# A change to a kernel

A Trainium2 kernel in raw Bass. Each change is traced through the code before it is run; then its result is given, and at the end why.

## The inputs

From the reference program:

~~~python
D_MODEL = 1024
BATCH = 1
SEQ = 1024
DEPTH = 1
CTX_LEN = 256
GRID_W = 64
EPS = 1e-6
N_MOD = 6
A_WIDTH = D_MODEL
A_GROUPS = 8
A_GROUP_DIM = A_WIDTH // A_GROUPS
A_CHUNK = 128
B_HEADS = 4
B_DK = D_MODEL // 2 // B_HEADS
B_DV = D_MODEL // B_HEADS
B_QK_WIDTH = B_HEADS * B_DK
B_V_WIDTH = B_HEADS * B_DV
GATE_RANK = 16
GATE_TEMP = 16.0
GLA_CHUNK = 64
D_FF = ((8 * D_MODEL // 3 + 255) // 256) * 256
IN_SIZES = (A_WIDTH, A_WIDTH, B_QK_WIDTH, B_QK_WIDTH, B_V_WIDTH, B_V_WIDTH,
            GATE_RANK, GATE_RANK, D_MODEL, D_MODEL)
_first_inputs = first_inputs
_narrow_inputs = first_inputs
LRU_WIDTH = D_MODEL
LRU_HEADS = 16
LRU_BLOCK = LRU_WIDTH // LRU_HEADS
CONV_WIDTH = 4
CONV_LEFT = 2
RGLRU_C = 8.0
N_DIR = 2
N_HEADS = 16
N_KV_HEADS = 4
HEAD_DIM = 64
GROUP = N_HEADS // N_KV_HEADS
WINDOW = 128
BLOCK = 128
D_FF_2 = ((8 * D_MODEL // 3 + 255) // 256) * 256
N_BRANCH = 2
Q_W = N_HEADS * HEAD_DIM
KV_W = N_KV_HEADS * HEAD_DIM
NEG_INF = -1e30
def setup_inputs(seed=0):
    out = dict(first_inputs(seed))
    for name, value in second_inputs(seed + 1).items():
        if name != "x":
            out[name + "_2"] = value
    return out
def setup_inputs(seed=0):
    import zlib
    import numpy as np
    out = dict(_drawn_inputs(seed))
    spreads = {}
    factors = {'b_alpha_f': 7.525,
     'b_alpha_b': 5.873,
     'b_gate_2': 33.739,
     'lru_ba_2': 61.502,
     'lru_bx_2': 42.102,
     'attn_sink_2': 8.0}
    for name, (base, spread) in spreads.items():
        noise = np.random.default_rng([zlib.crc32(name.encode()), seed]).standard_normal(out[name].shape)
        drawn = base * np.exp(spread * noise) if base else spread * noise
        out[name] = __import__('jax').numpy.asarray(drawn.astype(out[name].dtype))
    for name, factor in factors.items():
        out[name] = (out[name] * factor).astype(out[name].dtype)
    return out
~~~

## The kernel

This version passes the check below. Parts that the changes do not touch are left out, as marked.

~~~python
from contextlib import ExitStack
import numpy as np
import concourse.bass as bass
from concourse import mybir
F = mybir.dt.float32
R = mybir.dt.float32r
I32 = mybir.dt.int32
# ... lines 8 to 13 stand in the diff
EPS = 1e-6
NW = 4
NS = 2
NT = 4
# ... lines 18 to 23 stand in the diff
                continue
            if isinstance(t, list):
                self.wait(*t)
            elif self.seen.get(t[0], 0) < t[1]:
                self.seen[t[0]] = t[1]
                self.eng.wait_ge(self.sems(t[0]), t[1])
# ... lines 30 to 39 stand in the diff
        self.eng, self.n = eng, n
    def __call__(self, key, out, in_, *tokens):
        self.eng.wait(*tokens)
        self.n[key] = self.n.get(key, 0) + 16
        self.eng.eng.dma_start(out, in_).then_inc(self.eng.sems(key), 16)
        return (key, self.n[key])
def weight_order():
    order = [("al", 0)]
# ... lines 48 to 63 left out
    order = []
# ... lines 65 to 70 left out
def program(nc, D, out):
    top = ExitStack()
    with top:
# ... lines 74 to 78 left out
        PE, AC, DV, PO, SP = (Engine(n, e, sems) for n, e in (("pe", nc.tensor), ("ac", nc.scalar), ("dv", nc.vector), ("po", nc.gpsimd), ("sp", nc.sync)))
        dma = Dma(SP, {})
        dma_out = Dma(PO, dma.n)
        cnt = [0]
        def alloc(stack, shape, dt, name="t"):
            cnt[0] += 1
            return stack.enter_context(nc.sbuf_tensor(f"s_{name}{cnt[0]}", shape, dt))
        def A(shape, dt, name="t"):
            return alloc(top, shape, dt, name)
        def scratch(name, shape):
            return nc.dram_tensor("d_" + name, shape, F, kind="Internal").ap()
        XH = A([128, 8, T], R, "xh")
        XL = A([128, 8, T], R, "xl")
        WH = A([128, NW, 1024], R, "wh")
        WL = A([128, NW, 1024], R, "wl")
        WS = A([128, NS, 1024], F, "ws")
        RES = A([128, 8, T], F, "res")
        TMP = A([128, NT, 512], F, "tmp")
        ACC = A([128, T], F, "acc")
        RB = A([128, T], F, "rb")
        ident = A([128, 128], F, "ident")
        ones = A([128, 128], F, "ones")
        MOD = A([128, 48], F, "mod")
        MODC = A([128, 16], F, "modc")
        VEC = A([128, 240], F, "vec")
# ... lines 104 to 109 stand in the diff
        t_id = dma("ident", ident[:], D["ident"])
        t_ones = DV.do(lambda e: e.memset(ones[:], 1.0))
        t_eps = DV.do(lambda e: e.memset(eps[:], EPS))
        V = {}
        at = 0
        for name, n in VECTORS:
            V[name] = at
            at += n
# ... lines 118 to 128 stand in the diff
        def wload_to(n):
            while state["loaded"] < min(n, len(order)):
                i = state["loaded"]
                name, m = order[i]
                src = D["W" + name][m]
                cols = src.shape[1]
# ... lines 135 to 141 stand in the diff
                cols = D["W" + order[i][0]][order[i][1]].shape[1]
                hi, lo, src = WH[:, w, 0:cols], WL[:, w, 0:cols], WS[:, s, 0:cols]
                t1 = AC.do(lambda e: e.activation(hi, src, ACT.Copy), wload[i], wfree.get(i - NW))
                t2 = DV.do(lambda e: e.tensor_tensor(lo, src, hi.bitcast(F), ALU.subtract), wload[i], t1)
                wsplit[i] = [t1, t2]
                state["split"] += 1
        def wget(name, m):
            i = state["next"]
# ... lines 150 to 173 stand in the diff
                    w = i % NW
                    o = B[b][0:M, 0:n]
                    wh, wl = WH[:, w, k * M:(k + 1) * M], WL[:, w, k * M:(k + 1) * M]
                    if k == 0:
                        PE.wait(bfree[b], wsplit[i])
                    PE.quiet(lambda e: e.matmul(o, wh, xh, start=(k == 0), stop=False))
                    PE.quiet(lambda e: e.matmul(o, wh, xl, start=False, stop=False))
                    f = (lambda e: e.matmul(o, wl, xh, start=False, stop=(k == 7)))
                    if k < 7:
                        PE.quiet(f)
                    else:
                        out.append((b, PE.do(f)))
            return out
        def product(i, half, **kw):
            return products([i], half, **kw)[0]
        def split_to(hi, lo, src, *tokens):
            t1 = AC.do(lambda e: e.activation(hi, src, ACT.Copy), *tokens)
            t2 = DV.do(lambda e: e.tensor_tensor(lo, src, hi.bitcast(F), ALU.subtract), t1, *tokens)
            return [t1, t2]
        later = []
        def run_later():
            todo, later[:] = later[:], []
            for f in todo:
                f()
        written = {}
        ring = {"i": 0, "free": [None] * NT}
        def take():
            s = ring["i"] % NT
            ring["i"] += 1
            return s, ring["free"][s]
        def store(s, dst, src, name, *tokens):
            t = dma_out(f"so{s}", dst, src, *tokens)
            ring["free"][s] = t
# ... lines 207 to 240 stand in the diff
                    t2 = AC.do(lambda e: e.activation(h, q, ACT.Copy), t1, free)
                if todo:
                    todo()
                def todo(s=s, q=q, h=h, l=l, k=k, t2=t2):
                    if shift:
                        t3 = DV.do(lambda e: e.scalar_tensor_tensor(out=l, in0=q, scalar=shift(k), in1=h.bitcast(F), op0=ALU.add, op1=ALU.subtract), t2, free)
                    else:
                        t3 = DV.do(lambda e: e.tensor_tensor(l, q, h.bitcast(F), ALU.subtract), t2, free)
# ... lines 249 to 254 stand in the diff
        pc = ExitStack()
        CH = alloc(pc, [128, 8, TC], R, "ch")
        CL = alloc(pc, [128, 8, TC], R, "cl")
        p0 = ExitStack()
# ... lines 259 to 265 stand in the diff
        tad = [None, None]
        tx = [None] * 8
        tacc = [None, None]
        txc = dma("xc", XC[:], D["ctxT"])
        for k in range(8):
            t = dma(f"ad{k % 2}", AD[:, k % 2, :], D["ada"][k], tad[k % 2])
            tx[k] = dma(f"x{k}", RES[:, k, :], D["xT"][k])
# ... lines 273 to 278 left out
        tc_ = None
        for k in range(8):
            s, fr = take()
            q, x = TMP[:, s, 0:TC], XC[:, k, :]
            if k == 0:
                tc_ = AC.do(lambda e: e.activation(RB[:, 0:TC], x, ACT.Square), txc)
            else:
                t1 = AC.do(lambda e: e.activation(q, x, ACT.Square), txc, fr)
                tc_ = DV.do(lambda e: e.tensor_tensor(RB[:, 0:TC], RB[:, 0:TC], q, ALU.add), t1, tc_)
# ... lines 288 to 302 left out
        bada = VEC[:, V["b_ada"]:V["b_ada"] + 16]
        t_m1 = DV.do(lambda e: e.tensor_tensor(MOD[:, 0:16], mp[:, 0, :], bada, ALU.add), t, t_vec)
        t_m2 = DV.do(lambda e: e.tensor_tensor(MODC[:, 0:16], mp[:, 1, :], bada, ALU.add))
        bfree[0] = t_m2
# ... lines 307 to 325 stand in the diff
        dV = scratch("v", [10, 128, 1024])
        dVm = scratch("vm", [8, 128, 1024])
        dU = scratch("u", [8, 128, T])
# ... lines 329 to 334 left out
        banks["use"] = [0, 1, 2]
        def parts(ctx):
            p = [(TC, 0, 512, (XH, XL), None), (TC + 512, 1, 512, (XH, XL), None)]
# ... lines 338 to 343 stand in the diff
        LG = alloc(p1, [128, 2, 2, 512], F, "lg")
        cmask = alloc(p1, [128, 512], F, "cmask")
        cb = alloc(p1, [128, 1024], F, "cb")
        aw = alloc(p1, [128, 1024], F, "aw")
        t_wal = dma("wal", WA0[:], D["walpha"])
        t_cm = dma("cmask", cmask[:], D["cmask"])
        t_cb = dma("cb", cb[:], D["crow"])
        t_cb = AC.do(lambda e: e.activation(cb[:, :], cb[:, :], ACT.Silu), t_cb)
        t1 = AC.do(lambda e: e.activation(WAL[:, :, :], WA0[:, :, :], ACT.Copy), t_wal)
# ... lines 353 to 369 left out
        def project(name, m, ctx, put):
            i = wget(name, m)
            for col, h, n, X, tok in parts(ctx):
                b, t = product(i, h, X=X, n=n, tok=tok)
                run_later()
                put(m, col, n, B[b][:, 0:n], b, t)
                yield
            wdone(i, t)
        def put_plain(dst, name, off, scale=1.0):
            def put(m, col, n, ps, b, t):
                s, fr = take()
                o = TMP[:, s, 0:n]
                t2 = AC.do(lambda e: e.activation(o, ps, ACT.Copy, scale=scale), t, fr)
                bfree[b] = t2
                store(s, dst[m][:, col - off:col - off + n], o, (name, m), t2)
            return put
        def put_turned(dst, name, off, tbank):
            def put(m, col, n, ps, b, t):
                q = vf["i"] % 4
                vf["i"] += 1
                o = VF[q][:, 0:n]
                t2 = AC.do(lambda e: e.activation(o, ps, ACT.Copy), t, vf["free"][q])
                bfree[b] = t2
                def go():
                    vf["free"][q] = turned(o, n, col - off, m, dst, name, t2, tbank)
                later.append(go)
            return put
        def run(g):
            for _ in g:
                pass
        def beside(fill, work, rate, due=0.0):
            for _ in fill:
                due += rate
                while due >= 1:
                    due -= 1
                    next(work, 0)
                yield
# ... lines 407 to 429 stand in the diff
            for d in range(2):
                for h in range(4):
                    for col, n, ta in tal:
# ... lines 433 to 437 left out
                        bias = vec("b_al", 4 * d + h)
                        g0, g1 = LG[:, q, 0, 0:n], LG[:, q, 1, 0:n]
                        ps = B[b][:, 0:n]
# ... lines 441 to 443 left out
                        t3 = AC.do(lambda e: e.activation(g0, g0, ACT.Exp, scale=-1.0), t1)
# ... lines 445 to 465 left out
        def side():
            a, b = decays(), mods()
            for _ in range(60):
                next(a, 0)
                next(b, 0)
                yield
        run(beside(projections(), side(), 1))
        run_later()
# ... lines 474 to 479 stand in the diff
        TB, AB, KB, VB = 2, 3, 4, 5
        OB = [6, 7]
        gb, gk, gq = S2([128, 4, 128], F, "gb"), S2([128, 4, 128], F, "gk"), S2([128, 4, 128], F, "gq")
        gv = S2([128, 1024], F, "gv")
        ee_, ki_, ks_, kT_ = (S2([128, 4, 128], F, "e"), S2([128, 4, 128], F, "ki"), S2([128, 4, 128], F, "ks"), S2([128, 4, 128], F, "kt"))
        att = S2([128, 4, 128], F, "att")
# ... lines 486 to 494 left out
        def gla(d, pair, ctx):
            col = pair * 128
            fr = g_free[d]
            b, k, q, v, ee, ki, ks, kT, EB, EP = (x[d] for x in (gb, gk, gq, gv, ee_, ki_, ks_, kT_, EB_, EP_))
            tb = dma(f"gb{d}", b[:], dB[d][:, :, col:col + 128].rearrange("h p t -> p h t"), written[f"b{d}"], fr.get("b"))
# ... lines 500 to 611 left out
        def fill(names):
            table = {"v": (dVm, "vm"), "u": (dU, "u"), "r": (dR, "r"), "ga": (dGA, "ga"), "gb": (dGB, "gb")}
            for n in names:
                dst, key = table[n]
                put = put_turned(dst, key, TC, TB) if n == "v" else put_plain(dst, key, TC)
                for m in range(8):
                    yield from project(n, m, False, put)
        run(beside(fill(["v", "u", "r"]), in_turn(direction(0), direction(1), 2), 102 / 48))
# ... lines 620 to 625 stand in the diff
        lg = S3([128, 2, 1024], F, "lng")
        bs = S3([128, 1024], F, "bs")
        wsp = S3([128, 1024], F, "wsp")
# ... lines 629 to 635 left out
        def mlp():
# ... lines 637 to 706 left out
            for half in range(2):
                for m in range(8):
                    q = j % 3
                    j += 1
                    tu = dma(f"ld{q}", ld[:, q, :], dR[m][:, half * 512:half * 512 + 512], written[("r", m)], ldf[q])
# ... lines 712 to 719 left out
                    tg = AC.do(lambda e: e.activation(ld[:, q, :], ld[:, q, :], ACT.Silu), tu)
                    s, fr = take()
                    o = TMP[:, s, :]
                    t1 = DV.do(lambda e: e.scalar_tensor_tensor(out=o, in0=B[bk][:, :], scalar=vec("gn", m), in1=ld[:, q, :], op0=ALU.mult, op1=ALU.mult), t, tg, fr)
                    bfree[bk] = t1
                    ldf[q] = t1
                    store(s, dBo[m][:, half * 512:half * 512 + 512], o, ("bo", m), t1)
                    yield
            mt["oT"] = t
        run(beside(fill(["ga", "gb"]), mlp(), 56 / 30))
# ... lines 730 to 735 stand in the diff
        FH = alloc(p4, [128, 4, T], R, "fh")
        FL = alloc(p4, [128, 4, T], R, "fl")
        lqs = {"i": 0, "free": [None] * NQ}
        def fetch(src, name, *tokens):
# ... lines 740 to 753 left out
        def pairs(name, after, then=None):
            for p in range(4):
                ws = [wget(name, 2 * p), wget(name, 2 * p + 1)]
# ... lines 757 to 767 left out
        def gated(gate, key, add, toks):
            def after(m, h, b, t):
                q, tl = fetch(gate[m][:, h * 512:h * 512 + 512], key)
                y = RES[:, m, h * 512:h * 512 + 512]
                g = lq[:, q, :]
                ts = AC.do(lambda e: e.activation(g, g, ACT.Sigmoid), tl)
                if not add:
                    t1 = DV.do(lambda e: e.tensor_tensor(y, B[b][:, :], g, ALU.mult), t, ts, mt["oT"])
                    bfree[b] = t1
                else:
                    t0 = DV.do(lambda e: e.tensor_tensor(g, B[b][:, :], g, ALU.mult), t, ts)
                    bfree[b] = t0
                    t1 = DV.do(lambda e: e.tensor_tensor(y, y, g, ALU.add), t0)
                lqs["free"][q] = t1
                toks[(m, h)] = t1
# ... lines 783 to 794 left out
        def residual(gain, xsrc, key, tr, tacc):
            def after(m, h, b, t):
                q, tl = fetch(xsrc[m][:, h * 512:h * 512 + 512], key)
                y = RES[:, m, h * 512:h * 512 + 512]
                t1 = DV.do(lambda e: e.scalar_tensor_tensor(out=y, in0=B[b][:, :], scalar=gain(m), in1=lq[:, q, :], op0=ALU.mult, op1=ALU.add), t, tl, ygone.get((m, h)))
# ... lines 800 to 847 stand in the diff
                ws = [wget(two, t) for t in g]
                for h in range(2):
                    for m in range(8):
                        b = bank()
                        o = B[b][:, :]
                        for x, (i, tt) in enumerate(zip(ws, g)):
# ... lines 854 to 859 left out
                            if x < 1:
                                PE.quiet(f)
                            else:
                                t = PE.do(f)
                        y = RES[:, m, h * 512:h * 512 + 512]
# ... lines 865 to 927 stand in the diff
        dZ1 = scratch("z1", [8, 128, T])
        dM = scratch("mg", [8, 128, T])
        dQ2 = scratch("q2", [8, 128, T])
# ... lines 931 to 936 stand in the diff
        Rg = [RES[:, 2, :], RES[:, 3, :]]
        Ig = [RES[:, 4, :], RES[:, 5, :]]
        UP = S5([128, T + 3], F, "up")
        UH = S5([128, T], R, "uh")
        UL = S5([128, T], R, "ul")
        GL = S5([128, T], F, "gl")
        Z0 = S5([128, T], F, "z0")
        BD = S5([128, 512], F, "bd")
# ... lines 945 to 951 left out
        t1 = AC.do(lambda e: e.activation(s1, lam, ACT.Abs))
        t1 = AC.do(lambda e: e.activation(s1, s1, ACT.Exp, scale=-1.0), t1)
        t1 = AC.do(lambda e: e.activation(s1, s1, ACT.Ln, bias=ones[:, 0:1]), t1)
        t2 = DV.do(lambda e: e.tensor_scalar(s2, lam, -1.0, 0.0, ALU.mult, ALU.max))
        t2 = DV.do(lambda e: e.tensor_tensor(s2, s2, s1, ALU.add), t1, t2)
        t_spl = DV.do(lambda e: e.tensor_scalar(SPL[:, :], s2, -8.0, None, ALU.mult), t2)
# ... lines 958 to 964 stand in the diff
        def conv(m):
            UC = UCs[m % 2]
            tu = dma("up", UP[:, 2:T + 2], dU2[m], written[("u2", m)], fr.get("UP"), t_up)
            tb = dma("bd", BD[:], D["lruw"][m], fr.get("BD"))
# ... lines 969 to 981 left out
        def lru_tile(m):
            UC = UCs[m % 2]
            tuc, tbs, tsp = cv[m]
            tg = dma("gl", GL[:], dG2[m], written[("g2", m)], fr.get("GL"))
# ... lines 986 to 1051 left out
        def lru():
            yield from conv(0)
            yield
            for m in range(8):
# ... lines 1056 to 1062 left out
                while live:
                    live = next(front, 0) is None
                    live2 = next(back, 0) is None
# ... lines 1066 to 1084 stand in the diff
                yield from project("g2", m, False, pg)
                yield from project("z0", m, False, pz0)
            for m in range(2):
                yield from project("k2", m, False, put_plain(dK2, "k2", TC))
            for m in range(2):
                yield from project("v2", m, False, put_turned(dV2, "v2", TC, 2))
            for m in range(4):
                yield from project("q2", m, False, put_plain(dQ2, "q2", TC, scale=0.125))
            for m in range(4):
                yield from project("z1", m, False, put_tanh)
        vf["free"] = [xtok[0][7] + xtok[1][7]] * 4
        run(beside(fill_b(), lru(), 80 / 64))
# ... lines 1097 to 1102 stand in the diff
        K2 = S6([128, 2, T], R, "k2")
        QS = [S6([128, 4, 128], R, "qs") for _ in range(3)]
        PT = [S6([128, 4, 3, 128], F, "pt") for _ in range(2)]
        PR = [RES[:, 0:2, :].rearrange("p a t -> p (a t)")[:, 0:1536].rearrange("p (h s) -> p h s", h=4), S6([128, 4, 384], F, "pr"), S6([128, 4, 384], F, "pr")]
        Vt = RES[:, 3:6, :].rearrange("p a t -> p (a t)").rearrange("p (c q f) -> p c q f", c=8, q=2)
        QD = [ACC[:, 0:512].rearrange("p (h t) -> p h t", h=4), ACC[:, 512:1024].rearrange("p (h t) -> p h t", h=4),
              RB[:, 0:512].rearrange("p (h t) -> p h t", h=4)]
        KD = [RES[:, 7, :], RES[:, 2, :]]
# ... lines 1111 to 1118 left out
        one = {}
        units = [(pair, blk, kv) for pair in range(2) for blk in range(8) for kv in range(2)]
        def key_load(pair, x):
            src = dK2[pair][64 * x:64 * x + 64, :]
# ... lines 1123 to 1276 left out
        for q in range(2):
            for x in range(2):
                tV.append(dma(f"vt{q}{x}", Vt[:, :, q, 128 * x:128 * x + 64], dV2[:, :, 128 * q + 64 * x:128 * q + 64 * x + 64].rearrange("c p f -> p c f"), written["v2"], t_v0))
        one["sb"] = 0
        run(beside(fill_c(), attention(), 1, -1))
# ... lines 1282 to 1287 stand in the diff
        FL = alloc(p4, [128, 4, T], R, "fl")
        lqs["free"] = [None] * NQ
        banks["use"] = list(range(8))
        for h in range(2):
            load_split(dY, "y", h, pe_now())
# ... lines 1293 to 1307 stand in the diff
        p4.close()
VECTORS = [("b_ada", 48), ("n1", 8), ("n2", 8), ("b_al", 8), ("gn", 8), ("nm2", 8), ("lam", 16), ("lba", 16), ("lbx", 16),
           ("cw", 32), ("cb", 8), ("bg", 16), ("sink", 16), ("nf2", 8), ("nfin", 8), ("fin1", 8)]
assert sum(n for _, n in VECTORS) <= 240
def layout(x, c, ctx, c_ctx, w_ada, b_ada, norm1_g, w_in, ln_v_g, ln_v_b, w_spatial, b_spatial,
# ... lines 1313 to 1324 left out
    D = {}
# ... lines 1326 to 1363 left out
    bg = b_gate_2[0].reshape(2, 1024)[:, perm]
# ... lines 1365 to 1396 left out
~~~

## The check

Each version is built for the chip and then run in the instruction-level simulator with its race detector on. The run must end, and the outputs must be finite and agree with the reference within bounds. A version can fail by a data race, a semaphore race, a deadlock, NaN or inf, wrong values, a read of memory that it has not written, or a refusal by the build. The simulator fills memory that was never written with NaN and refuses most reads of bytes that still belong to an earlier tile. The race detector takes semaphore waits and drains, with what follows from them, as order. Queue order serves between TensorE's matmuls and transposes, except in the row-tile case below; on another engine it does not order a compute instruction's write after an earlier compute instruction's read, whatever the distance. It also counts as data races, when nothing orders them, two engines on one PSUM bank and 32-partition quadrant, reads included; two matmuls from different row tiles of one tiling mode into one bank and quadrant; and two Pool instructions in which different Q7 cores both read or both write the same 16 partitions, the cores being counted from each operand's start partition. A wait on an engine's compute instruction covers its earlier compute instructions. Most reads of SBUF or PSUM bytes last written under another tensor's name are refused, padding included.

## Change 1, to the kernel above

~~~diff
--- before.py
+++ after.py
@@ -8,6 +8,7 @@
 ALU = mybir.AluOpType
 ACT = mybir.ActivationFunctionType
 AX = mybir.AxisListType
+MARKS = []
 T = 1024
 TC = 256
 NF = 22
@@ -18,6 +19,7 @@
 class Engine:
     def __init__(self, name, eng, sems):
         self.name, self.eng, self.sems, self.n, self.seen = name, eng, sems, 0, {}
+        self.cnt = 0
     def wait(self, *tokens):
         for t in tokens:
             if t is None:
@@ -30,10 +32,12 @@
     def do(self, fn, *tokens):
         self.wait(*tokens)
         self.n += 1
+        self.cnt += 1
         fn(self.eng).then_inc(self.sems(self.name), 1)
         return (self.name, self.n)
     def quiet(self, fn, *tokens):
         self.wait(*tokens)
+        self.cnt += 1
         fn(self.eng)
 class Dma:
     def __init__(self, eng, n):
@@ -104,6 +108,9 @@
         GS = A([128, 24], F, "gs")
         eps = A([128, 1], F, "eps")
         BG2 = A([128, 8], F, "bg2")
+        RC = A([128, 2, 4], F, "rc")
+        R12 = A([128, 2, 4], F, "r12")
+        FN = A([128, 8], F, "fn")
         B = [top.enter_context(nc.psum_tensor(f"p_{i}", [128, 512], F)) for i in range(8)]
         bfree = [None] * 8
         t_vec = dma("vec", VEC[:], D["vec"])
@@ -118,11 +125,16 @@
         t_bg2 = DV.do(lambda e: e.tensor_scalar(BG2[:, :], VEC[:, V["bg"] + 8:V["bg"] + 16], 0.5, None, ALU.mult), t_vec)
         def vec(name, m):
             return VEC[:, V[name] + m:V[name] + m + 1]
+        def mark(name):
+            MARKS.append((name, PE.cnt))
+        def so_far(skip=()):
+            t = [(e.name, e.n) for e in (PE, AC, DV, PO) if e.n]
+            return t + [(k, v) for k, v in dma.n.items() if not k.startswith(("ws",) + tuple(skip))]
+        def join(tokens):
+            for e in (AC, DV, PO, SP):
+                e.wait(tokens)
         def barrier(skip=()):
-            t = [(e.name, e.n) for e in (PE, AC, DV) if e.n]
-            t += [(k, v) for k, v in dma.n.items() if not k.startswith(("ws",) + tuple(skip))]
-            for e in (AC, DV, SP):
-                e.wait(t)
+            join(so_far(skip))
         order = weight_order()
         wsplit, wfree, wload = {}, {}, {}
         state = {"next": 0, "loaded": 0, "split": 0}
@@ -135,7 +147,7 @@
                 wload[i] = dma(f"ws{i % NS}", WS[:, i % NS, 0:cols], src, wsplit.get(i - NS))
                 state["loaded"] += 1
         def wsplit_to(n):
-            while state["split"] < min(n, len(order)):
+            while state["split"] < min(n, len(order)) and (state["split"] < NW or state["split"] - NW in wfree):
                 i = state["split"]
                 wload_to(i + 1)
                 s, w = i % NS, i % NW
@@ -150,24 +162,30 @@
             assert order[i] == (name, m), (order[i], name, m)
             state["next"] += 1
             wsplit_to(i + 3)
-            wload_to(i + 5)
+            wload_to(state["split"] + NS)
+            assert i in wsplit
             return i
         def wdone(i, token):
             wfree[i] = token
+            wsplit_to(state["next"] + 2)
         banks = {"use": [0, 1, 2], "n": 0}
         def bank():
             b = banks["use"][banks["n"] % len(banks["use"])]
             banks["n"] += 1
             return b
         xtok = [[None] * 8, [None] * 8]
-        def products(ws, half, M=128, X=None, n=512, tok=None, mid=None):
+        defer = {}
+        def products(ws, half, M=128, X=None, n=512, tok=None, mids=None):
             H, L = X or (XH, XL)
             tok = tok or xtok[half]
             bs = [bank() for _ in ws]
+            mids = dict(mids or {}, **{})
+            mids.update(defer)
+            defer.clear()
             out = []
             for k in range(8):
-                if k == 5 and mid:
-                    mid()
+                if k in mids:
+                    mids[k]()
                 PE.wait(tok[k])
                 xh, xl = H[:, k, half * n:half * n + n], L[:, k, half * n:half * n + n]
                 for b, i in zip(bs, ws):
@@ -207,34 +225,63 @@
             for key in {name, name[0] if isinstance(name, tuple) else name}:
                 written.setdefault(key, []).append(t)
             return t
-        def square_sum(x, c, n, first, tx, tacc):
-            a = ACC[:, c:c + n]
+        def square_sum(x, c, n, first, tx, tacc, eng=None, acc=None, scale=1.0):
+            a = (acc if acc is not None else ACC)[:, c:c + n]
             if first:
-                return AC.do(lambda e: e.activation(a, x, ACT.Square), tx, tacc)
+                return AC.do(lambda e: e.activation(a, x, ACT.Square, scale=scale), tx, tacc)
             s, fr = take()
             q = TMP[:, s, 0:n]
-            t1 = AC.do(lambda e: e.activation(q, x, ACT.Square), tx, fr)
-            t2 = DV.do(lambda e: e.tensor_tensor(a, a, q, ALU.add), t1, tacc)
+            t1 = AC.do(lambda e: e.activation(q, x, ACT.Square, scale=scale), tx, fr)
+            t2 = (eng or DV).do(lambda e: e.tensor_tensor(a, a, q, ALU.add), t1, tacc)
             ring["free"][s] = t2
             return t2
-        def rms_sum(c, n, tacc):
+        rc = {"i": 0, "free": [None, None]}
+        def rms_cols(c, n, tacc, acc=None):
+            a = acc if acc is not None else ACC
             b = bank()
-            t = PE.do(lambda e: e.matmul(B[b][:, 0:n], ones[:], ACC[:, c:c + n], start=True, stop=True), bfree[b], tacc, t_ones)
+            for j in range(n // 128):
+                f = (lambda e: e.matmul(B[b][:, j:j + 1], a[:, c + 128 * j:c + 128 * j + 128], ones[:, 0:1], start=True, stop=True))
+                if j < n // 128 - 1:
+                    PE.quiet(f, bfree[b], tacc, t_ones)
+                else:
+                    t = PE.do(f, bfree[b], tacc, t_ones)
             return b, t
-        def rms_scale(c, n, bt, trb):
+        def root(r, ps, t, *more):
+            t1 = AC.do(lambda e: e.activation(r, ps, ACT.Sqrt, bias=eps[:, 0:1], scale=1.0 / 1024), t, t_eps, *more)
+            return t1, DV.do(lambda e: e.reciprocal(r, r), t1)
+        def diagonal(r, n, t):
+            s, fr = take()
+            m = n // 128
+            o = TMP[:, s, 0:n].rearrange("p (c t) -> p c t", c=m)
+            return s, DV.do(lambda e: e.tensor_tensor(o, ident[:, :].rearrange("p (o t) -> p o t", o=1).to_broadcast([128, m, 128]),
+                                                      r.rearrange("p (c o) -> p c o", o=1).to_broadcast([128, m, 128]), ALU.mult), t, t_id, fr)
+        def spread(st, n):
+            s, t = st
+            b = bank()
+            t2 = PE.do(lambda e: e.matmul(B[b][:, 0:n], ones[:], TMP[:, s, 0:n], start=True, stop=True), t, bfree[b])
+            ring["free"][s] = t2
+            return b, t2
+        def rms_scale(bt, n):
             b, t = bt
-            r = RB[:, c:c + n]
-            t2 = AC.do(lambda e: e.activation(r, B[b][:, 0:n], ACT.Sqrt, bias=eps[:, 0:1], scale=1.0 / 1024), t, t_eps, trb)
-            bfree[b] = t2
-            return DV.do(lambda e: e.reciprocal(r, r), t2)
-        def norm_tiles(src, c, n, trb, scale, shift, H, L, ready, free):
+            q = rc["i"] % 2
+            rc["i"] += 1
+            r = RC[:, q, 0:n // 128]
+            t1, t2 = root(r, B[b][:, 0:n // 128], t, rc["free"][q])
+            bfree[b] = t1
+            st = diagonal(r, n, t2)
+            rc["free"][q] = st[1]
+            return st
+        def norm_tiles(src, c, n, bt, scale, shift, H, L, ready, free, tg=None, hooks=None):
             outs, todo = [], None
-            r = RB[:, c:c + n]
+            b, trb = bt
+            r = B[b][:, 0:n]
             for k in range(8):
+                if hooks and k in hooks:
+                    hooks[k]()
                 s, fr = take()
                 q, x = TMP[:, s, 0:n], src[:, k, c:c + n]
                 h, l = H[:, k, c:c + n], L[:, k, c:c + n]
-                t1 = DV.do(lambda e: e.scalar_tensor_tensor(out=q, in0=x, scalar=scale(k), in1=r, op0=ALU.mult, op1=ALU.mult), trb, ready[k], fr)
+                t1 = DV.do(lambda e: e.scalar_tensor_tensor(out=q, in0=x, scalar=scale(k), in1=r, op0=ALU.mult, op1=ALU.mult), trb, tg, ready[k], fr)
                 if shift:
                     t2 = AC.do(lambda e: e.activation(h, q, ACT.Identity, bias=shift(k)), t1, free)
                 else:
@@ -249,6 +296,7 @@
                     ring["free"][s] = [t2, t3]
                     outs.append([t2, t3])
             todo()
+            bfree[b] = t1
             return outs
         def pe_now():
             return ("pe", PE.n)
@@ -259,7 +307,7 @@
         sc2 = alloc(p0, [128, 8, 2], F, "sc2")
         AD = alloc(p0, [128, 2, 2048], F, "ad")
         XC = alloc(p0, [128, 8, TC], F, "xc")
-        mrow = WS[0:2, :, :].rearrange("p s n -> p (s n)")
+        mrow = alloc(p0, [2, 2048], F, "mrow")
         t_cc = dma("cc", sc2[:], D["cc"])
         t_sc = AC.do(lambda e: e.activation(sc2[:, :, :], sc2[:, :, :], ACT.Silu), t_cc)
         banks["use"] = [4, 5, 6, 7]
@@ -307,19 +355,16 @@
         n1 = VEC[:, V["n1"]:V["n1"] + 8]
         t_g1 = DV.do(lambda e: e.scalar_tensor_tensor(out=GS[:, 0:8], in0=MOD[:, 8:16], scalar=1.0, in1=n1, op0=ALU.add, op1=ALU.mult), t_m1)
         t_g2 = DV.do(lambda e: e.scalar_tensor_tensor(out=GS[:, 8:16], in0=MODC[:, 8:16], scalar=1.0, in1=n1, op0=ALU.add, op1=ALU.mult), t_m2)
-        b = bank()
-        t = PE.do(lambda e: e.matmul(B[b][:, 0:TC], ones[:], RB[:, 0:TC], start=True, stop=True), tc_, t_ones)
-        trc = rms_scale(0, TC, (b, t), t)
-        bt = [rms_sum(512 * h, 512, tacc[h]) for h in range(2)]
-        ctok = norm_tiles(XC, 0, TC, [trc, t_g2], lambda k: GS[:, 8 + k:9 + k], lambda k: MODC[:, k:k + 1], CH, CL, [txc] * 8, None)
+        wsplit_to(NW)
+        st = [rms_scale(rms_cols(0, TC, tc_, RB), TC)]
         for h in range(2):
-            trb = rms_scale(512 * h, 512, bt[h], ctok[7] if h == 0 else None)
-            xtok[h] = norm_tiles(RES, 512 * h, 512, [trb, t_g1], lambda k: GS[:, k:k + 1], lambda k: MOD[:, k:k + 1], XH, XL, tx, None)
-        wload[-1] = t_m2
-        barrier(("vec", "ident"))
-        wsplit_to(2)
-        wload_to(3)
-        p0.close()
+            st.append(rms_scale(rms_cols(512 * h, 512, tacc[h]), 512))
+        ctok = norm_tiles(XC, 0, TC, spread(st[0], TC), lambda k: GS[:, 8 + k:9 + k], lambda k: MODC[:, k:k + 1], CH, CL, [txc] * 8, None, t_g2)
+        norm1 = lambda h: norm_tiles(RES, 512 * h, 512, spread(st[1 + h], 512), lambda k: GS[:, k:k + 1], lambda k: MOD[:, k:k + 1], XH, XL, tx, None, t_g1)
+        xtok[0] = norm1(0)
+        free0 = so_far(("vec", "ident"))
+        xtok[1] = norm1(1)
+        mark("proj")
         dB = [scratch("bf", [4, 128, T + TC]), scratch("bb", [4, 128, T + TC])]
         dK = scratch("k", [4, 128, T + TC])
         dQ = scratch("q", [4, 128, T])
@@ -338,6 +383,8 @@
             if ctx:
                 p = [(0, 0, 256, (CH, CL), ctok)] + p
             return p
+        p0.close()
+        join(free0)
         AL = alloc(p1, [128, T + TC], R, "al")
         WAL = alloc(p1, [128, 2, 512], R, "wal")
         WA0 = alloc(p1, [128, 2, 512], F, "wa0")
@@ -407,23 +454,29 @@
             for _ in work:
                 yield
         def projections():
-            for m in range(4):
-                yield from project("k", m, True, put_plain(dK, "k", 0))
+            yield from project("k", 3, True, putk)
             for m in range(8):
                 yield from project("vv", m, True, put_turned(dV, "v", 0, 3))
             for m in range(4):
                 yield from project("q", m, False, put_plain(dQ, "q", TC, scale=float(128 ** -0.5)))
-        i = wget("al", 0)
+        banks["use"] = list(range(8))
+        ws = [wget("al", 0)] + [wget("k", m) for m in range(3)]
         tal = []
+        putk = put_plain(dK, "k", 0)
         for col, h, n, X, tok in parts(True):
-            b, t = product(i, h, X=X, n=n, tok=tok)
+            r = products(ws, h, X=X, n=n, tok=tok)
+            b, t = r[0]
             o = AL[:, col:col + n]
             t2 = AC.do(lambda e: e.activation(o, B[b][:, 0:n], ACT.Copy), t)
             lo = AL[32:64, col:col + n]
             t3 = DV.do(lambda e: e.tensor_tensor(lo, B[b][32:64, 0:n], lo.bitcast(F), ALU.subtract), t2)
             bfree[b] = t3
             tal.append((col, n, [t2, t3]))
-        wdone(i, t)
+            for m in range(3):
+                putk(m, col, n, B[r[1 + m][0]][:, 0:n], *r[1 + m])
+        for i in ws:
+            wdone(i, r[-1][1])
+        banks["use"] = [0, 1, 2]
         def decays():
             tlg = [None, None]
             j = 0
@@ -474,6 +527,7 @@
         barrier(("st", "so"))
         p1.close()
         pc.close()
+        mark("gla")
         p2 = ExitStack()
         S2 = lambda shape, dt, name="t": [alloc(p2, shape, dt, name) for _ in range(2)]
         banks["use"] = [0, 1]
@@ -620,6 +674,7 @@
         run_later()
         barrier(("st", "so"))
         p2.close()
+        mark("mlp")
         p3 = ExitStack()
         S3 = lambda shape, dt, name="t": alloc(p3, shape, dt, name)
         vn = S3([128, 4, 1024], F, "vn")
@@ -730,6 +785,7 @@
         run_later()
         barrier(("st", "so"))
         p3.close()
+        mark("branches")
         p4 = ExitStack()
         NQ = 4
         lq = alloc(p4, [128, NQ, 512], F, "lq")
@@ -800,48 +856,38 @@
                 bfree[b] = t1
                 lqs["free"][q] = t1
                 tr[(m, h)] = t1
-                tacc[h] = square_sum(y, 512 * h, 512, m == 0, t1, tacc[h])
+                tacc[h] = square_sum(y, 512 * h, 512, m == 0, t1, tacc[h], eng=PO)
             return after
-        def normed(scale, shift, tr, tacc):
-            def then(h, t):
-                bt = rms_sum(512 * h, 512, tacc[h]) if h else None
-                if h == 0:
-                    pend["mid"] = lambda: pend.update(bt=rms_sum(0, 512, tacc[0]), done=None)
-                    pend["fin"] = lambda: finish(0, pend["bt"], t)
-                else:
-                    finish(1, bt, t)
-            def finish(h, bt, t):
-                trb = rms_scale(512 * h, 512, bt, None)
-                xtok[h] = norm_tiles(RES, 512 * h, 512, trb, scale, shift, XH, XL, [tr[(k, h)] for k in range(8)], t)
-            return then
-        pend = {}
         def pairs_normed(name, after, scale, shift, tr, tacc):
+            st = {}
+            def norm(h, free, hooks=None):
+                xtok[h] = norm_tiles(RES, 512 * h, 512, spread(st[h], 512), scale, shift, XH, XL, [tr[(k, h)] for k in range(8)], free, hooks=hooks)
+            def sums(h):
+                st[h] = rms_scale(rms_cols(512 * h, 512, tacc[h]), 512)
             for p in range(4):
                 ws = [wget(name, 2 * p), wget(name, 2 * p + 1)]
                 for h in range(2):
-                    mid = None
-                    if p == 3 and h == 1:
-                        mid = lambda: pend.update(bt=rms_sum(0, 512, tacc[0]))
-                    r = products(ws, h, mid=mid)
-                    if mid:
-                        first_half(scale, shift, tr, t0)
-                    for x, (b, t) in enumerate(r):
-                        after(2 * p + x, h, b, t)
+                    last = p == 3 and h == 1
+                    r = products(ws, h, mids={4: lambda: sums(0)} if last else None)
+                    def rest():
+                        for x, (b, t) in enumerate(r):
+                            after(2 * p + x, h, b, t)
+                    if last:
+                        norm(0, t0, {3: rest})
+                    else:
+                        rest()
                     if h == 0:
-                        t0 = t
+                        t0 = r[1][1]
                 for i in ws:
-                    wdone(i, t)
-            second_half(scale, shift, tr, tacc, t)
-        def first_half(scale, shift, tr, t):
-            trb = rms_scale(0, 512, pend["bt"], None)
-            xtok[0] = norm_tiles(RES, 0, 512, trb, scale, shift, XH, XL, [tr[(k, 0)] for k in range(8)], t)
-        def second_half(scale, shift, tr, tacc, t):
-            trb = rms_scale(512, 512, rms_sum(512, 512, tacc[1]), None)
-            xtok[1] = norm_tiles(RES, 512, 512, trb, scale, shift, XH, XL, [tr[(k, 1)] for k in range(8)], t)
+                    wdone(i, r[1][1])
+            t1 = r[1][1]
+            defer[3] = lambda: sums(1)
+            defer[6] = lambda: norm(1, t1)
+        mark("wo")
         tr, tacc = {}, [None, None]
         pairs_normed("wo", residual(lambda m: MOD[:, 16 + m:17 + m], D["xT"], None, tr, tacc),
                      lambda k: GS[:, 16 + k:17 + k], lambda k: MOD[:, 24 + k:25 + k], tr, tacc)
-        def ffn(one, two, gate_first, gain, tr, tacc, mid_last):
+        def ffn(one, two, gate_first, gain, tr, tacc, mid_last, sums):
             ffree = [None] * 4
             ftok = {}
             def second(g, last):
@@ -865,63 +911,85 @@
                         tr[(m, h)] = DV.do(lambda e: e.scalar_tensor_tensor(out=y, in0=B[b][:, :], scalar=gain(m), in1=y, op0=ALU.mult, op1=ALU.add), t, tr.get((m, h)))
                         bfree[b] = tr[(m, h)]
                         if last:
-                            tacc[h] = square_sum(y, 512 * h, 512, m == 0, tr[(m, h)], tacc[h])
-                            if h == 1 and m == 2:
-                                mid_last()
+                            sums(m, h, y)
+                            if h == 1 and m in mid_last:
+                                mid_last[m]()
                 for i in ws:
                     wdone(i, t)
                 for tt in g:
                     ffree[tt % 4] = t
+            def first(tt, ws, h):
+                s = tt % 4
+                r = products(ws, h)
+                (bg, tg), (bu, tu) = r if gate_first else r[::-1]
+                q, fr = take()
+                y = TMP[:, q, :]
+                t2 = AC.do(lambda e: e.activation(y, B[bg][:, :], ACT.Silu), tg, fr)
+                t3 = DV.do(lambda e: e.tensor_tensor(y, B[bu][:, :], y, ALU.mult), tu, t2)
+                bfree[bg], bfree[bu] = t2, t3
+                ftok[(tt, h)] = split_to(FH[:, s, h * 512:h * 512 + 512], FL[:, s, h * 512:h * 512 + 512], y, t3, ffree[s])
+                ring["free"][q] = ftok[(tt, h)]
+                ffn_x[h] = r[1][1]
             for gi, g in enumerate(GROUPS):
-                for tt in g:
-                    ws = [wget(one, tt), wget(one, NF + tt)]
-                    s = tt % 4
+                if gi == 0:
+                    ws = {tt: [wget(one, tt), wget(one, NF + tt)] for tt in g}
                     for h in range(2):
-                        r = products(ws, h)
-                        (bg, tg), (bu, tu) = r if gate_first else r[::-1]
-                        q, fr = take()
-                        y = TMP[:, q, :]
-                        t2 = AC.do(lambda e: e.activation(y, B[bg][:, :], ACT.Silu), tg, fr)
-                        t3 = DV.do(lambda e: e.tensor_tensor(y, B[bu][:, :], y, ALU.mult), tu, t2)
-                        bfree[bg], bfree[bu] = t2, t3
-                        ftok[(tt, h)] = split_to(FH[:, s, h * 512:h * 512 + 512], FL[:, s, h * 512:h * 512 + 512], y, t3, ffree[s])
-                        ring["free"][q] = ftok[(tt, h)]
-                    for i in ws:
-                        wdone(i, r[1][1])
-                    ffn_x["last"] = r[1][1]
+                        for tt in g:
+                            first(tt, ws[tt], h)
+                    for tt in g:
+                        for i in ws[tt]:
+                            wdone(i, ffn_x[1])
+                else:
+                    for tt in g:
+                        ws = [wget(one, tt), wget(one, NF + tt)]
+                        for h in range(2):
+                            first(tt, ws, h)
+                        for i in ws:
+                            wdone(i, ffn_x[1])
                 if gi:
                     second(GROUPS[gi - 1], False)
             second(GROUPS[-1], True)
         ffn_x = {}
+        mark("ffn1")
         dX = scratch("x2", [8, 128, T])
         xst = {}
         tacc = [None, None]
         tfin = {}
-        def between(h):
+        t_fn = DV.do(lambda e: e.tensor_tensor(FN[:, :], VEC[:, V["fin1"]:V["fin1"] + 8], VEC[:, V["nm2"]:V["nm2"] + 8], ALU.mult), t_vec)
+        tacc2 = [None, None]
+        two = {}
+        def sums1(m, h, y):
+            tacc2[h] = square_sum(y, 512 * h, 512, m == 0, tr[(m, h)], tacc2[h], acc=RB, scale=vec("fin1", m))
+            tacc[h] = square_sum(y, 512 * h, 512, m == 0, tr[(m, h)], tacc[h], eng=PO)
+        def cols2(h):
+            b1, t1 = rms_cols(512 * h, 512, tacc[h])
+            b2, t2 = rms_cols(512 * h, 512, tacc2[h], RB)
+            r, r12 = RC[:, h, :], R12[:, h, :]
+            ta, tb = root(r, B[b1][:, 0:4], t1, rc["free"][h])
+            bfree[b1] = ta
+            t = DV.do(lambda e: e.tensor_tensor(r12, B[b2][:, 0:4], r, ALU.mult), t2, tb)
+            bfree[b2] = t
+            t = DV.do(lambda e: e.tensor_tensor(r12, r12, r, ALU.mult), t)
+            ta, t = root(r12, r12, t)
+            t = DV.do(lambda e: e.tensor_tensor(r12, r12, r, ALU.mult), t)
+            two[h] = [diagonal(r12, 512, t), diagonal(r, 512, tb)]
+            rc["free"][h] = two[h][1][1]
+        def norm2(h, free, hooks=None):
             c = 512 * h
-            trb = rms_scale(c, 512, rms_sum(c, 512, tacc[h]), None)
-            ta = None
+            b12 = spread(two[h][0], 512)
+            b, t1 = spread(two[h][1], 512)
+            xtok[h] = norm_tiles(RES, c, 512, b12, lambda k: FN[:, k:k + 1], None, XH, XL, [tr[(k, h)] for k in range(8)], free, t_fn, hooks)
             for k in range(8):
                 x = RES[:, k, c:c + 512]
-                t = DV.do(lambda e: e.scalar_tensor_tensor(out=x, in0=x, scalar=vec("fin1", k), in1=RB[:, c:c + 512], op0=ALU.mult, op1=ALU.mult), trb)
-                tfin[(k, h)] = t
-                ta = square_sum(x, c, 512, k == 0, t, ta or trb)
-                xst[(k, h)] = dma(f"x{k}", dX[k][:, c:c + 512], x, t)
+                t = DV.do(lambda e: e.scalar_tensor_tensor(out=x, in0=x, scalar=vec("fin1", k), in1=B[b][:, :], op0=ALU.mult, op1=ALU.mult), t1)
+                xst[(k, h)] = dma_out(f"xo{k}", dX[k][:, c:c + 512], x, t)
                 written.setdefault("x2", []).append(xst[(k, h)])
-            return ta
-        def again(h, ta, free):
-            c = 512 * h
-            trb = rms_scale(c, 512, rms_sum(c, 512, ta), None)
-            xtok[h] = norm_tiles(RES, c, 512, trb, lambda k: vec("nm2", k), None, XH, XL, [tfin[(k, h)] for k in range(8)], free)
-        def mid1():
-            ta = between(0)
-            pend["again"] = lambda: again(0, ta, ffn_x["last"])
-        ffn("f1", "f2", False, lambda m: MOD[:, 40 + m:41 + m], tr, tacc, mid1)
-        pend["again"]()
-        again(1, between(1), ffn_x["last"])
-        wsplit_to(state["next"] + 2)
-        barrier(("x",))
-        p4.close()
+            bfree[b] = t
+        ffn("f1", "f2", False, lambda m: MOD[:, 40 + m:41 + m], tr, tacc, {2: lambda: cols2(0), 4: lambda: norm2(0, ffn_x[0])}, sums1)
+        free_ffn = so_far(("xo",))
+        defer[3] = lambda: cols2(1)
+        defer[6] = lambda: norm2(1, ffn_x[1])
+        mark("lru")
         dU2 = scratch("u2", [8, 128, T])
         dG2 = scratch("g2", [8, 128, T])
         dZ0 = scratch("z0", [8, 128, T])
@@ -931,6 +999,16 @@
         dK2 = scratch("k2", [2, 128, T])
         dV2 = scratch("v2", [8, 128, 256])
         dY = scratch("y", [8, 128, T])
+        pu, pg, pz0 = put_plain(dU2, "u2", TC), put_plain(dG2, "g2", TC), put_plain(dZ0, "z0", TC)
+        ws = [wget(n, 0) for n in ("u2", "g2", "z0")]
+        for h in range(2):
+            r = products(ws, h)
+            for put, (b, t) in zip((pu, pg, pz0), r):
+                put(0, TC + 512 * h, 512, B[b][:, :], b, t)
+        for i in ws:
+            wdone(i, r[2][1])
+        p4.close()
+        join(free_ffn)
         p5 = ExitStack()
         S5 = lambda shape, dt, name="t": alloc(p5, shape, dt, name)
         UCs, HH, SQ = [RES[:, 0, :], RES[:, 1, :]], RES[:, 6, :], RES[:, 7, :]
@@ -958,7 +1036,7 @@
         t_up = DV.do(lambda e: e.memset(UP[:], 0.0))
         banks["use"] = [0, 1]
         fr = {}
-        xs = list(xst.values())
+        xs = list(xst.values()) + xtok[0] + xtok[1]
         for k in (("UC", 0), ("UC", 1), "HH", "SQ", ("G", 0), ("G", 1)):
             fr[k] = xs
         mid = {"n": 0}
@@ -1066,19 +1144,6 @@
                     live = live or live2
                     if live:
                         yield
-        def fill_pair(a, b, ka, kb, pa, pb):
-            ws = [wget(ka, a), wget(kb, b)]
-            for h in range(2):
-                r = products(ws, h)
-                pa(a, TC + 512 * h, 512, B[r[0][0]][:, :], *r[0])
-                pb(b, TC + 512 * h, 512, B[r[1][0]][:, :], *r[1])
-            for i in ws:
-                wdone(i, r[1][1])
-        pu, pg, pz0 = put_plain(dU2, "u2", TC), put_plain(dG2, "g2", TC), put_plain(dZ0, "z0", TC)
-        banks["use"] = [0, 1, 2, 3]
-        fill_pair(0, 0, "u2", "g2", pu, pg)
-        run(project("z0", 0, False, pz0))
-        banks["use"] = [0, 1]
         def fill_b():
             for m in range(1, 8):
                 yield from project("u2", m, False, pu)
@@ -1097,6 +1162,7 @@
         run_later()
         barrier(("st", "so"))
         p5.close()
+        mark("att")
         p6 = ExitStack()
         S6 = lambda shape, dt, name="t": alloc(p6, shape, dt, name)
         K1 = S6([128, 2, T], R, "k1")
@@ -1282,6 +1348,7 @@
         run_later()
         barrier()
         p6.close()
+        mark("wo2")
         p4 = ExitStack()
         lq = alloc(p4, [128, NQ, 512], F, "lq")
         FH = alloc(p4, [128, 4, T], R, "fh")
@@ -1293,15 +1360,24 @@
         ygone.clear()
         tr, tacc = {}, [None, None]
         pairs_normed("wo2", residual(lambda m: ones[:, 0:1], dX, "x2", tr, tacc), lambda k: vec("nf2", k), None, tr, tacc)
+        mark("ffn2")
         tacc = [None, None]
+        def sums2(m, h, y):
+            tacc[h] = square_sum(y, 512 * h, 512, m == 0, tr[(m, h)], tacc[h], eng=PO if h == 0 else DV)
+        fin = {}
+        def last_sums(h):
+            fin[h] = rms_scale(rms_cols(512 * h, 512, tacc[h]), 512)
         def last_norm(h):
             c = 512 * h
-            trb = rms_scale(c, 512, rms_sum(c, 512, tacc[h]), None)
+            b, trb = spread(fin[h], 512)
             for k in range(8):
                 x = RES[:, k, c:c + 512]
-                t = DV.do(lambda e: e.scalar_tensor_tensor(out=x, in0=x, scalar=vec("nfin", k), in1=RB[:, c:c + 512], op0=ALU.mult, op1=ALU.mult), trb)
+                t = DV.do(lambda e: e.scalar_tensor_tensor(out=x, in0=x, scalar=vec("nfin", k), in1=B[b][:, :], op0=ALU.mult, op1=ALU.mult), trb)
                 dma(f"x{k}", out[k][:, c:c + 512], x, t)
-        ffn("f12", "f22", True, lambda m: ones[:, 0:1], tr, tacc, lambda: last_norm(0))
+            bfree[b] = t
+        ffn("f12", "f22", True, lambda m: ones[:, 0:1], tr, tacc, {2: lambda: last_sums(0), 4: lambda: last_norm(0)}, sums2)
+        mark("fin")
+        last_sums(1)
         last_norm(1)
         assert state["next"] == len(order)
         SP.wait([(k, v) for k, v in dma.n.items()])
~~~

### Trace

1. The diff, hunk by hunk.
   - `MARKS`, `cnt`, `mark`: Python counters only.
   - `RC`, `R12`, `FN`: small SBUF tiles. `mrow`: its own [2, 2048] tile in `p0`, no longer in `WS`.
   - `so_far`/`join`: the barrier is split, and PO is added to it.
   - `wsplit_to`, `wget`, `wdone`: weight-slot bookkeeping over `NW` = 4 and `NS` = 2.
   - `products`: `mids` and `defer` callbacks between k steps.
   - `square_sum`: optional engine (PO), accumulator and scale.
   - `rms_cols`, `root`, `diagonal`, `spread`, `rms_scale`, `norm_tiles`: the norm factor goes through PSUM columns, a diagonal in `TMP`, and a second matmul into a bank.
   - First norm: three `rms_scale` calls, then `spread` and `norm_tiles` for ctx, h = 0 and h = 1; `p0` closes later.
   - Four-weight first projection on 8 banks.
   - `pairs_normed`, `ffn`, `cols2`, `norm2`: deferred norms; `dma_out` on `xo{k}`.
   - u2/g2/z0 first tiles move before `p4.close()`; `last_sums`/`last_norm`.

2. Space in the first phase, with `mrow` now separate. Top tiles in bytes: XH and XL 65536, WH and WL 32768, WS 8192, RES 32768, TMP 8192, ACC and RB 8192, ident and ones 1024, MOD 192, MODC 64, VEC 960, GS 96, eps 4, BG2 32, and RC, R12, FN 96. The total is 158116. CH and CL add 16384, giving 174500. `p0` adds 64 + 16384 + 8192 + 8192 = 32832, giving 207332. The Trainium skill puts usable SBUF at about 208 KiB, so about 5500 bytes remain before padding. That fits. Lines 329 to 334, which now run before `p0.close()`, are left out.

3. Can the weight slots deadlock or be overrun when four weights are held? `wsplit_to` advances only while `state["split"] - NW in wfree`, so every split into a reused slot has a real token to wait on. `wload_to(state["split"] + NS)` reaches at most index split + 1, whose `wsplit.get(i - NS)` is split − 1, already made. For al 0, k 0, k 1, k 2 the earlier `wsplit_to(NW)` has split all four. Every token waited on comes from an instruction emitted earlier, so no cycle arises.

4. `rms_cols`: four one-column matmuls into one bank, each with `start=True`. By the Trainium skill's PSUM page, `first_mm` clears bits and not data, so the earlier columns keep their values. Only the last increments, and a wait on it covers the earlier ones. `norm_tiles` takes its one PSUM input as `in1=r`, with `in0` in SBUF, and `cols2` also has only one PSUM input per instruction. Legal.

5. `TMP` slots under `diagonal`. `take()` returns `s, ring["free"][s]` and moves on; the next user of the slot waits for whatever token then stands in `ring["free"][s]`. `diagonal` takes a slot and returns `s` with its DV token without setting `ring["free"][s]`. Only `spread` sets it: `ring["free"][s] = t2`. Question: can four more takes come between a `diagonal` and its `spread`?

6. First norm, by hand. Let the ring index be i before `st = [rms_scale(rms_cols(0, TC, tc_, RB), TC)]`.
   - ctx diagonal: slot i. Half-0 diagonal: slot i+1. Half-1 diagonal: slot i+2.
   - `ctok = norm_tiles(XC, 0, TC, spread(st[0], TC), ...)`: `spread` reads and frees slot i, then the loop takes eight slots.
   - k = 0: slot i+3. k = 1: slot i+4, which is slot i and waits for `spread`'s PE token. k = 2: slot i+5, which is slot i+1, the half-0 diagonal, not yet read. k = 3: slot i+2, the half-1 diagonal.

   At k = 2 `fr` is the token of the slot's use before the diagonal, so DV writes `q` into columns 0 to 255 of slot i+1 with no wait on any reader. `xtok[0] = norm1(0)` is emitted only afterwards, and its `spread(st[1], 512)` makes PE read `TMP[:, s, 0:512]` of that slot.

7. Is that PE read ordered with the k = 2 write by something else? The read waits for `t`, the diagonal's DV token, which precedes the k = 2 write, and for `bfree[b]`. With banks 4 to 7 and counter N, the three `rms_cols` take N, N+1 and N+2, the ctx `spread` takes N+3, and the half-0 `spread` returns to N's bank. Its `bfree` is the AC token of `root` for ctx, also older than the k = 2 write. PE's previous instruction is the ctx `spread`, which waits only for the ctx diagonal and its bank. So PE does not wait for the DV write.

   In the other direction, the k = 2 write waits for `trb` (the ctx `spread`), `tg`, `ready` and a stale `fr`, none of which follows the half-0 `spread` on PE. The two accesses to slot i+1 are unordered. Whichever lands first, this is a write by DV and a read by PE on the same bytes with no semaphore between. At k = 6 the same slot is written again, at k = 3 and k = 7 slot i+2.

   If the write lands first, the ones-matmul also sums normalised context in place of the diagonal, which would give wrong factors.

8. The same question later. In `pairs_normed`, `sums(0)` at k = 4 takes one slot and `norm(0)` calls `spread` before any other take; safe. The hook at k = 3 of `norm_tiles` takes two slots while the k = 2 slot is pending, and k = 3 takes the fourth. The k = 2 `todo` sets its token before the k = 4 take, so exactly four slots suffice. `defer[3]` and `defer[6]` have no take between them.

9. `ffn1` end: `cols2(0)` after m = 2 takes two diagonal slots, j and j+1. `sums1` takes two per m: m = 3 gets j+2 and j+3, m = 4 gets j and j+1 again. Only after that does `mid_last[4]` run `norm2(0)` and `spread` both. AC's squares overwrite the diagonals, and PE waits only for the old diagonal tokens and older bank tokens, so the race recurs. In `ffn2`, `last_sums(0)` takes one slot and m = 3 and 4 take one each, so only three are in use; that closes.

10. Pool adds in `square_sum`: both operands are in SBUF, the start partition is 0, and each waits for the AC square and the prior `tacc`. `free0` covers the `p0` readers before `join`, and `AL` is written only after it. Both close.

11. The earliest fault is in the first norm: three diagonals are parked in a four-slot ring, and the next `norm_tiles` reuses two of those slots before their `spread` reads them. It depends on no left-out line and is present on every schedule. `ffn1` repeats it. Wrong values may follow, but the detector should meet the unordered PE read and DV write on `TMP` first. The forecast is a data race.

Verdict before the run: it fails with a data race (chance of passing: 3 in 100).

### Result

The version failed with a data race.

~~~text
RaceCondition: Single-core race (core 0)
WRITE(s_tmp7) without proper synchronization with prior op READ(s_tmp7) which is PE instruction #60, but this WRITE is only synchronized with PE instructions through #59.
Prior Instruction I-374 :  PE Matmult wait:S[q_ac]>=34 out=[dt.float32@p_4_set:[[512, 128], [1, 512]]] in=[dt.float32@s_tmp7_set+1536:[[2048, 128], [1, 512]], dt.float32@s_ones11_set:[[128, 128], [1, 128]]] start_tensor_calc=True stop_tensor_calc=True tile_size=(128, 128) tile_position=(0, 0)  update:S[q_pe]++1
Current Instruction I-336 : DVE TensorScalarPtr out=[dt.float32@s_tmp7_set+1536:[[2048, 128], [1, 256]]] in=[dt.float32@s_xc25_set+512:[[2048, 128], [1, 256]], dt.float32@s_gs15_set+10:[[24, 128], [1, 1]], dt.float32@p_7_set:[[512, 128], [1, 256]]] op0=AluOpType.mult reverse0=False op1=AluOpType.mult reverse1=False apply_transpose=False is_tensor_scalar_addr=False is_scalar_tensor_tensor=True is_tensor_tensor_scan=False negate_second_output=False  update:S[q_dv]++1
~~~

## Trying a fix

Steps 6 and 7 found it: I-374 is the half-0 `spread` reading `TMP` slot 3 (+1536) into bank 4; I-336 is the ctx k = 2 write to that slot. Step 9 repeats it. A repair parks factors in `RC` and builds each `diagonal` inside its `spread`.

~~~diff
--- before.py
+++ after.py
@@ -109,5 +109,5 @@
         eps = A([128, 1], F, "eps")
         BG2 = A([128, 8], F, "bg2")
-        RC = A([128, 2, 4], F, "rc")
+        RC = A([128, 3, 4], F, "rc")
         R12 = A([128, 2, 4], F, "r12")
         FN = A([128, 8], F, "fn")
@@ -236,5 +236,5 @@
             ring["free"][s] = t2
             return t2
-        rc = {"i": 0, "free": [None, None]}
+        rc = {"i": 0, "free": [None] * 3}
         def rms_cols(c, n, tacc, acc=None):
             a = acc if acc is not None else ACC
@@ -257,5 +257,7 @@
                                                       r.rearrange("p (c o) -> p c o", o=1).to_broadcast([128, m, 128]), ALU.mult), t, t_id, fr)
         def spread(st, n):
-            s, t = st
+            r, t, q = st
+            s, t = diagonal(r, n, t)
+            rc["free"][q] = t
             b = bank()
             t2 = PE.do(lambda e: e.matmul(B[b][:, 0:n], ones[:], TMP[:, s, 0:n], start=True, stop=True), t, bfree[b])
@@ -264,12 +266,10 @@
         def rms_scale(bt, n):
             b, t = bt
-            q = rc["i"] % 2
+            q = rc["i"] % 3
             rc["i"] += 1
             r = RC[:, q, 0:n // 128]
             t1, t2 = root(r, B[b][:, 0:n // 128], t, rc["free"][q])
             bfree[b] = t1
-            st = diagonal(r, n, t2)
-            rc["free"][q] = st[1]
-            return st
+            return r, t2, q
         def norm_tiles(src, c, n, bt, scale, shift, H, L, ready, free, tg=None, hooks=None):
             outs, todo = [], None
@@ -973,6 +973,5 @@
             ta, t = root(r12, r12, t)
             t = DV.do(lambda e: e.tensor_tensor(r12, r12, r, ALU.mult), t)
-            two[h] = [diagonal(r12, 512, t), diagonal(r, 512, tb)]
-            rc["free"][h] = two[h][1][1]
+            two[h] = [(r12, t, h), (r, tb, h)]
         def norm2(h, free, hooks=None):
             c = 512 * h
~~~

Each `diagonal` is now followed at once by its matmul, which sets the slot's token, so no `take()` falls between. Three pending factors fit three `RC` slots, and `cols2` keeps its pair in `R12` and `RC` until both spreads. `RC` grows by 16 bytes per partition. Bank order is unchanged. The main risk is a later race that this early one hid, in the moved `p0` or `p4` release or in left-out lines. Chance of passing: 66 in 100.

The patched version passed the check.

The run confirms the forecast: no hidden race showed. The patch cures the fault, since each `diagonal` is followed at once by its reader, which sets the token. It gives up an overlap: after `defer[3]` only the factor is ready, and at `defer[6]` PE waits for DV to build the diagonal. The `cols2` lines mend `ffn1`, though no run tested them alone; the patched version was not run on a chip.

## Why change 1 failed

The check's rule decides the case: between DV and PE, a write must be ordered after an earlier read of the same bytes by a semaphore wait or a drain, or by what follows from them, and queue order cannot do it. A ring slot carries that order only once its token names the reader, which here happens in `spread`.

A chip is exposed too: the Trainium skill calls unsynchronized access to one memory a real hazard, and a write landing first would corrupt the norm factor. The run does not show such a bad value: in the message the read is the prior instruction. The earlier passing kernel kept the factor in `RB`, with no parked diagonals.

The trace in hindsight. The forecast of the trace was right, and steps 6 and 7 decided it; the message bears out the slot, the bank and the missing wait that they name. Step 4's count of four one-column matmuls holds for `n` = 512; the context call, with `n` = 256, issues two, which changes nothing. The recounts of 207332 and about 5500 hold. Step 3's order after `("al", 0)` rests on left-out lines. The build doubts close, since the program ran to a race. Step 9's second fault in `ffn1` was not reached; by the code it is real, and the patched version lacks it because `cols2` now parks only the two factors, in `R12` and `RC`, and `norm2` builds each diagonal inside its `spread`.

To carry over. When a change parks a value in a ring slot for a later reader, count the takes between the write and the emission of that reader, and check that the slot's free token already names the reader when the ring comes round.
